# A change to a kernel

A Trainium2 kernel in raw Bass. Each change is traced through the code before it is run; then its result is given, and at the end why.

## The inputs

From the reference program:

~~~python
D_MODEL = 1024
BATCH = 1
SEQ = 256
DEPTH = 1
D_CONV = 512
CONV_GROUPS = 8
CONV_WIDTH = 3
HG_HEADS = 4
HG_KD = 128
HG_VD = 128
D_HG = HG_HEADS * HG_KD
D_MIX = D_CONV + D_HG
D_IN = 3 * D_CONV + 4 * D_HG
CHUNK = 32
PEER_HEADS = 8
N_KEYS = 128
N_EXPERTS = N_KEYS * N_KEYS
D_QUERY = 256
HALF_Q = D_QUERY // 2
PEER_TOPK = 16
TOKEN_BLOCK = 128
EPS = 1e-6
N_META = 16
GRID_W = 64
NA_WIN_ROWS = 8
NA_WIN_COLS = 16
NA_HEADS = 8
NA_HEAD_DIM = 64
NA_WIDTH = NA_HEADS * NA_HEAD_DIM
GLA_HEADS = 4
GLA_DK = 64
GLA_DV = 128
GLA_KW = GLA_HEADS * GLA_DK
GLA_VW = GLA_HEADS * GLA_DV
GLA_GATE_RANK = 16
GLA_GATE_TAU = 16.0
GLA_CHUNK = 64
MIX_WIDTH = NA_WIDTH + GLA_VW
IN_COLS = 3 * NA_WIDTH + 2 * GLA_KW + 2 * GLA_VW + 2 * GLA_GATE_RANK
D_FF = 2816
CONV_W = 3
RMS_EPS = 1e-6
_drawn_inputs = setup_inputs
def setup_inputs(seed=0):
    out = dict(first_inputs(seed))
    for name, value in second_inputs(seed + 1).items():
        if name != "x":
            out[name + "_2"] = value
    return out
def setup_inputs(seed=0):
    import zlib
    import numpy as np
    out = dict(_drawn_inputs(seed))
    spreads = {}
    factors = {'hg_lb_logits': 3.21, 'ffn_conv_b_2': 3.546}
    for name, (base, spread) in spreads.items():
        noise = np.random.default_rng([zlib.crc32(name.encode()), seed]).standard_normal(out[name].shape)
        drawn = base * np.exp(spread * noise) if base else spread * noise
        out[name] = __import__('jax').numpy.asarray(drawn.astype(out[name].dtype))
    for name, factor in factors.items():
        out[name] = (out[name] * factor).astype(out[name].dtype)
    return out
~~~

## The kernel

This version passes the check below. Parts that the changes do not touch are left out, as marked.

~~~python
import itertools
from contextlib import ExitStack
import numpy as np
import concourse.bass as bass
from concourse import mybir
ALU = mybir.AluOpType
ACT = mybir.ActivationFunctionType
AX = mybir.AxisListType
F32 = mybir.dt.float32
F32R = mybir.dt.float32r
U32 = mybir.dt.uint32
# ... lines 12 to 17 stand in the diff
NEG = -3.0e38
HALVES = (0, 1)
# ... lines 20 to 24 left out
for _name, _n in (("norm_mix", 8), ("norm_ffn", 8), ("norm_f", 8), ("conv_w", 12), ("conv_gain", 4),
                  ("lb", 8), ("hg_gain", 1), ("mix_pre", 8), ("na_gain", 4), ("bias_g", 4),
                  ("gla_gain", 1), ("mix_post", 8), ("ffn_pre", 8), ("fconv_w", 132), ("fconv_b", 44),
# ... lines 28 to 38 left out
    def by(self, name):
        self.made += 1
        assert self.at[name] == self.made, (name, self.made)
        return self.sem, 1
    def end(self):
        return self.sem, len(self.at)
class Psum:
    def __init__(self, banks):
        self.banks, self.turn, self.held, self.tiles, self.left = banks, 0, set(), {}, [None] * len(banks)
    def add(self, name, emptied, hold=False):
        while self.turn % 8 in self.held:
            self.turn += 1
        b = self.turn % 8
        self.turn += 1
        self.tiles[name] = (b, self.left[b])
        self.left[b] = emptied
        if hold:
            self.held.add(b)
    def release(self, name):
        self.held.discard(self.tiles[name][0])
# ... lines 59 to 69 left out
def eight(a):
    return a.rearrange("p (k t) -> p k t", k=8)
def grid(a):
    return a[:, :, 16:L].rearrange("p j (n c) -> p j n c", c=64)
def build(nc, xT, metaT, vec, keysT, rpb, w_in, w_out, wq, u_tab, v_tab, w_in2, up_f, up_b, w_o2,
          w_ff1, w_ff2, out):
    ctx = ExitStack()
    with ctx:
        def sb(name, shape, dt=F32):
            return ctx.enter_context(nc.sbuf_tensor(name, shape, dt))
        ring = sb("ring", [P, 8192])
        bias = sb("bias", [P, 16 * L])
        one = sb("one", [P, P])
        blk = sb("blk", [P, P])
        ident = sb("ident", [P, P])
# ... lines 85 to 89 left out
        eps = sb("eps", [P, 1])
        upz = sb("upz", [32, 512])
        ids = sb("ids", [P, 2 * P], U32)
        tix = sb("tix", [P, 2 * 256], U32)
        LOW = 25300
        deck = ctx.enter_context(ExitStack())
        arena = deck.enter_context(nc.sbuf_tensor("arena", [P, LOW], F32))
        parts1 = deck.enter_context(ExitStack())
        WH1, WL1 = (parts1.enter_context(nc.sbuf_tensor(n, [P, 4, 1024], F32R)) for n in ("wh1", "wl1"))
        XH1, XL1 = (parts1.enter_context(nc.sbuf_tensor(n, [P, 8, T], F32R)) for n in ("xh1", "xl1"))
# ... lines 100 to 109 stand in the diff
            return vecs[:, VEC[name] + i:VEC[name] + i + n]
        def cutter(at, end):
# ... lines 112 to 141 left out
        H0 = arena[:, 4352:6528].rearrange("p (k t) -> p k t", k=8)
# ... lines 143 to 149 left out
        SC = [take(2048) for _ in HALVES]
# ... lines 151 to 163 left out
        UT = eight(arena[:, 0:8 * L])
        MX = eight(arena[:, 2176:4352])
# ... lines 166 to 175 left out
        WR = eight(arena[:, 6528:6528 + 8 * L])
# ... lines 177 to 184 left out
        RS2 = take2(L)
# ... lines 186 to 190 left out
        SQN, RN = four(KEN.rearrange("p i n -> p (i n)")[:, 0:4 * L]), RS2
        MS = take2(96)
# ... lines 193 to 196 left out
        la4, pr4, eb4, ea4, sqg4, rg4 = (four(x) for x in (LA, PR, EB, EA, SQG, RG))
        OG = GV
# ... lines 199 to 212 stand in the diff
        chunks[0] = [(128, cols(w_in, 1664, 2048)[0][1])]
        chunks += [cols(w_out, 512 * j, 512 * j + 512) for j in range(2)]
# ... lines 215 to 219 left out
        v1 = w_ff1.rearrange("(k p) n -> p k n", p=P)
# ... lines 221 to 226 left out
        FIRST4, LAST4 = 9, 22
        def place_of(n):
            return n % (4 if FIRST4 <= n < LAST4 else 2)
        def slot(n):
            s = place_of(n)
            space = ring if s < 2 else high
            s %= 2
            return space[:, s * 4096:(s + 1) * 4096].rearrange("p (k n) -> p k n", k=NK)
        slot_sem = [ctx.enter_context(nc.semaphore(f"slot{i}")) for i in range(4)]
# ... lines 236 to 241 left out
        def steps(name, names):
            return Steps(ctx.enter_context(nc.semaphore(name)), names)
        def line(name):
            return ctx.enter_context(nc.semaphore(name))
        R4, R8 = range(4), range(8)
        l_x = [line(f"xin{i}") for i in R4]
        l_vec, l_key, l_up, l_bias, l_meta, l_out = (line(n) for n in ("vec", "key", "up", "rpb", "meta", "out"))
        FIRST_IN = (line("first"), 16)
        VEC_IN, KEY_IN, UP_IN, BIAS_IN, META_IN = (l_vec, 16), (l_key, 16), (l_up, 32), (l_bias, 512), (l_meta, 16)
        const = steps("const", ["eps", "one", "id0", "ident", "b0", "b1", "blk", "m0", "mask1", "io0", "iota",
# ... lines 252 to 254 left out
        class Norm:
            def __init__(self, name, squares=True, scaled=R8):
                self.sq = steps(name + "_sq", list(R8)) if squares else None
                self.sum = steps(name + "_sum", [0])
# ... lines 259 to 265 stand in the diff
        ON_POOL = (1, 5, 7)
        ml = [steps("ml_dve", [k for k in MORDER if k not in ON_POOL]), steps("ml_pool", ON_POOL)]
        front = steps("front_dve", [("xl", k) for k in R8] + [("n1", x) for x in range(3)] +
                      [(x, j) for x in "qfg" for j in R4] + ["square"] + [("n2", x) for x in range(3)])
        lower = steps("lower", ["mx", "d0", "d1", "sum", "inv", "lb", "omlb"])
# ... lines 271 to 273 left out
        q_a = steps("q_act", [(x, j) for j in R4 for x in ("e", "q")] + ["ln", "exp"])
# ... lines 275 to 332 left out
        jn_a = [steps(f"join_act{i}", ["sq", "ln", "exp"] + JP) for i in HALVES]
# ... lines 334 to 376 left out
        wo_t = steps("wo_pe", list(R8))
        wo_a = steps("wo_act", [(k, x) for k in R8 for x in ("c", "sq")])
# ... lines 379 to 401 stand in the diff
        for j in R4:
            bank.add(("q", j), q_a["q", j])
            if j == 1:
                bank.add("n1", n1.rs["col ln"])
# ... lines 406 to 595 left out
        bank.add("n4", n4.rs["ln"], hold=True)
        for k in R8:
# ... lines 598 to 615 stand in the diff
            return bank[name]
        freed = {17: lin_t["z"], 18: lin_t["gv", 3], 19: lin_t["gs", 3], 20: wo_t[3], 21: wo_t[7]}
# ... lines 618 to 622 left out
        for n, (c, _, _, last) in enumerate(jobs2):
            if last:
                freed[c] = f_lo[n]
# ... lines 626 to 628 left out
        def row_used(g):
            kind, k = GATHERS[g]
# ... lines 631 to 637 stand in the diff
            return slot(c)[:, 0:nk, 128 * j:128 * j + 128], hi, lo
        def split_high(e, n, jobs, wh, wl, made, used):
            if n >= len(jobs):
                return
            src, hi, _ = pieces(n, jobs, wh, wl)
# ... lines 643 to 648 left out
            e.activation(hi, src, ACT.Copy).then_inc(*made.by(n))
        def split_low(e, n, jobs, wh, wl, made, low):
            if n >= len(jobs):
                return
            src, hi, lo = pieces(n, jobs, wh, wl)
            e.wait_ge(*made[n])
            e.tensor_tensor(lo, src, hi, ALU.subtract).then_inc(*low.by(n))
        def multiply(e, n, b, jobs, wh, wl, low, used, H, Lo, k0, k1, ks, N, ready=None):
            _, hi, lo = pieces(n, jobs, wh, wl)
            e.wait_ge(*low[n])
            for k in range(k0, k1):
                for x, (W, X) in enumerate(((hi, H), (lo, H), (hi, Lo))):
                    if ready and x != 1:
                        e.wait_ge(*ready(k, x))
                    m = e.matmul(b[:, 0:N], W[:, k - k0, :], X[:, k, :], start=(k == 0 and x == 0),
                                 stop=(k == ks - 1 and x == 2))
            m.then_inc(*used.by(n))
# ... lines 666 to 669 left out
        def halve(e, n, sq, after):
            e.wait_ge(*after)
            for x, w in enumerate((4, 2, 1)):
                if x:
                    e.wait_ge(*front[n, x - 1])
                e.tensor_tensor(sq[:, 0:w, :], sq[:, 0:w, :], sq[:, w:2 * w, :], ALU.add).then_inc(*front.by((n, x)))
        def square_sums(e, norm, name, N, sq):
            b = fresh(e, name)
            for k in R8:
                e.wait_ge(*norm.sq[k])
                m = e.matmul(b[:, 0:N], one[:, :], sq[:, k, :], start=(k == 0), stop=(k == 7))
            m.then_inc(*norm.sum.by(0))
        def inverse_root(e, norm, name, N, rs, width):
            e.wait_ge(*norm.sum[0])
            e.activation(rs, bank[name][:, 0:N], ACT.Ln, bias=eps[:, 0:1], scale=1.0 / width).then_inc(*norm.rs.by("ln"))
            e.wait_ge(*norm.rs["ln"])
            e.activation(rs, rs, ACT.Exp, scale=-0.5).then_inc(*norm.rs.by("exp"))
        def scaled(e, norm, k, X, gain, rs, to):
            e.scalar_tensor_tensor(out=to[:, k, :], in0=X[:, k, :], scalar=V(gain, k), in1=rs, op0=ALU.mult,
                                   op1=ALU.mult).then_inc(*norm.out.by(k))
        def flip128(e, dst, src):
            n = src.shape[0]
            return e.transpose(dst, src, ident[0:n, 0:n])
# ... lines 693 to 696 left out
        def _(e):
            xv = xT.rearrange("(k p) t -> p k t", p=P)
            e.dma_start(slot(0)[:, :, 0:128], cols(w_in, 1536, 1664)[0][1]).then_inc(FIRST_IN[0], 16)
            for i in R4:
                e.dma_start(XT[:, 2 * i:2 * i + 2, :], xv[:, 2 * i:2 * i + 2, :]).then_inc(l_x[i], 16)
            for n, pieces_ in enumerate(chunks):
# ... lines 703 to 706 left out
                for off, src in pieces_:
                    k, m = src.shape[1], src.shape[2]
                    e.dma_start(slot(n)[:, 0:k, off:off + m], src).then_inc(slot_sem[place_of(n)], 16)
                if n == 6:
                    e.dma_start(KEY, keysT).then_inc(l_key, 16)
                if n == 6:
                    e.wait_ge(*const["bias0"])
                    for r in R4:
                        half, i = r % 2, r // 2
                        for h in R8:
                            src = bass.AP(rpb.tensor, (h * 7 + 3 - r) * 64 * 31 + 15, [[30, 64], [64 * 31, 4], [1, 64]])
                            dst = bi[64 * half:64 * half + 64, 2 * h + i, 16:L].rearrange("p (a c) -> p a c", c=64)
# ... lines 719 to 727 stand in the diff
            def tile1(t, name, ready=None):
                multiply(e, t, fresh(e, name), jobs1, WH1, WL1, w_lo, w_used, XH1, XL1, 0, 8, 8, T, ready)
            for j in R4:
                tile1(j, ("q", j), None if j else lambda k, x: front["xl", k] if x else xh[k])
                if j == 1:
                    b = fresh(e, "n1")
                    e.wait_ge(*const["one"])
                    e.wait_ge(*front["n1", 2])
                    e.matmul(b[:, 0:T], one[:, :], SQ[:, 0, :], start=True, stop=True)
                    for i in HALVES:
                        m = e.matmul(b[:, T + i:T + i + 1], SQ[:, 0, 128 * i:128 * i + 128], one[:, 0:1], start=True, stop=True)
                    m.then_inc(*n1.sum.by(0))
# ... lines 740 to 743 left out
            for j in R4:
                _, hi, lo = pieces(8 + j, jobs1, WH1, WL1)
                e.wait_ge(*w_lo[8 + j])
                for k in HALVES:
                    for i in HALVES:
                        tk = slice(128 * i, 128 * i + 128)
# ... lines 750 to 755 left out
            def conv_norm(j):
                b = fresh(e, ("cn", j))
                e.wait_ge(*cn_a[j, "sq"])
                e.matmul(b[:, 0:T], blk[:, :], four(CC)[:, j, :], start=True, stop=True).then_inc(*cn_t.by(j))
# ... lines 760 to 766 left out
            def recurrence():
                e.wait_ge(*const["ident"])
# ... lines 769 to 775 left out
                for i in HALVES:
                    b = fresh(e, ("at", i))
                    for h in R4:
                        tk = slice(128 * i, 128 * i + 128)
# ... lines 780 to 820 left out
            def x1_tile(j, ks):
                _, hi, lo = pieces(28 + j, jobs1, WH1, WL1)
# ... lines 823 to 860 left out
            for i in HALVES:
                tk = slice(128 * i, 128 * i + 128)
# ... lines 863 to 935 left out
            def linear():
# ... lines 937 to 1013 left out
                for h in R4:
                    b = fresh(e, ("osum", h))
                    e.wait_ge(*og_a["sq", h])
                    e.matmul(b[:, 0:L], one[:, :], sqg4[:, h, :], start=True, stop=True).then_inc(*og_t.by(("sum", h)))
            def near():
# ... lines 1019 to 1071 left out
                for j in R4:
                    m = e.matmul(b[:, 0:L], one[:, :], SQN[:, j, :], start=(j == 0), stop=(j == 3))
                m.then_inc(*nn.sum.by(0))
                yield
                yield
            braid(near(), linear())
# ... lines 1078 to 1091 stand in the diff
            e.wait_ge(*landed[20])
            e.wait_ge(*landed[21])
            for k in range(6):
                fresh(e, ("wo", k))
                out_tile(k, 0, 4)
            for k in R8:
                if k >= 6:
# ... lines 1099 to 1131 stand in the diff
                e.preload_act_table_set("natural_log_exp_and_others")
            def copy(to, src, done, scale=1.0):
                e.activation(to, src, ACT.Copy, scale=scale).then_inc(*done)
            def squares(norm, k, to, src):
                e.activation(to[:, k, :], src, ACT.Square).then_inc(*norm.sq.by(k))
            def split1(n):
                split_high(e, n, jobs1, WH1, WL1, w_hi, w_used)
            def sigmoid(x, s):
                e.activation(x, x, ACT.Ln, bias=1.0).then_inc(*s.by("ln"))
                e.wait_ge(*s["ln"])
                e.activation(x, x, ACT.Exp, scale=-1.0).then_inc(*s.by("exp"))
# ... lines 1143 to 1156 left out
            for i, (x, d) in enumerate(((e0, "d0"), (e1, "d1"))):
                e.wait_ge(*lower[d])
                e.activation(x, x, ACT.Exp).then_inc(*lower_e.by(i))
            split1(3)
            e.wait_ge(*n1.sum[0])
            for x, a, b in (("", RS1, bank["n1"][:, 0:T]), ("col ", RC1, bank["n1"][:, T:T + 2])):
                e.activation(a, b, ACT.Ln, bias=eps[:, 0:1], scale=1.0 / D).then_inc(*n1.rs.by(x + "ln"))
                e.wait_ge(*n1.rs[x + "ln"])
                e.activation(a, a, ACT.Exp, scale=-0.5).then_inc(*n1.rs.by(x + "exp"))
            for j in R4:
                split1(4 + j)
                e.wait_ge(*front["q", j])
                e.activation(four(E1)[:, j, :], bank["q", j][:, 0:T], ACT.Exp, scale=-1.0).then_inc(*q_a.by(("e", j)))
# ... lines 1170 to 1172 left out
            for j in R4:
                split1(8 + j)
                e.wait_ge(*front["f", j])
                e.activation(four(E2)[:, j, :], bank["f", j][:, 0:T], ACT.Exp, scale=-1.0).then_inc(*f_a.by(j))
# ... lines 1177 to 1180 left out
            e.activation(E3, E2, ACT.Ln).then_inc(*f_a.by("lnf"))
            e.wait_ge(*hg_v["G"])
            e.activation(DEC, g3[:, :, 31:32].rearrange("p n c -> p (n c)"), ACT.Exp).then_inc(*f_a.by("dec"))
            e.activation(E1, GG, ACT.Exp).then_inc(*f_a.by("e1"))
            split1(13)
            e.activation(E2, GG, ACT.Exp, scale=-1.0).then_inc(*f_a.by("e2"))
            e.wait_ge(*hg_v["e3"])
            e.activation(E3, E3, ACT.Exp).then_inc(*f_a.by("e3"))
# ... lines 1189 to 1192 left out
            for j in R4:
# ... lines 1194 to 1197 left out
                e.activation(four(E1)[:, j, :], bank["g", j][:, 0:T], ACT.Exp, scale=-1.0).then_inc(*g_a.by(("e", j)))
# ... lines 1199 to 1204 left out
            def cn_root(j):
                r_ = four(RS)[:, j, :]
                e.wait_ge(*cn_t[j])
                e.activation(r_, bank["cn", j][:, 0:T], ACT.Ln, bias=eps[:, 0:1],
                             scale=1.0 / 64).then_inc(*cn_a.by((j, "ln")))
# ... lines 1210 to 1237 left out
            def recurrence():
# ... lines 1239 to 1254 left out
                for half in HALVES:
# ... lines 1256 to 1258 left out
                    e.activation(E1[:, 512 * half:512 * half + 512], bank["hsum", half][:, :], ACT.Ln, bias=eps[:, 0:1],
                                 scale=1.0 / 128).then_inc(*r_a.by(("ln", half)))
# ... lines 1261 to 1278 left out
            for i in HALVES:
                tk = slice(128 * i, 128 * i + 128)
# ... lines 1281 to 1300 left out
            def join(i):
# ... lines 1302 to 1317 left out
                sq = SC[i][:, 0:8 * (c1 - c0)].rearrange("p (k t) -> p k t", k=8)
# ... lines 1319 to 1360 left out
            def linear():
# ... lines 1362 to 1423 left out
                for h in R4:
                    e.wait_ge(*og_a[h])
                    e.activation(sqg4[:, h, :], OG[:, h, :], ACT.Square).then_inc(*og_a.by(("sq", h)))
                for h in R4:
                    e.wait_ge(*og_t["sum", h])
                    e.activation(rg4[:, h, :], bank["osum", h][:, 0:L], ACT.Ln, bias=eps[:, 0:1],
                                 scale=1.0 / 128).then_inc(*og_a.by((h, "ln")))
                    e.wait_ge(*og_a[h, "ln"])
                    e.activation(rg4[:, h, :], rg4[:, h, :], ACT.Exp, scale=-0.5).then_inc(*og_a.by((h, "exp")))
            def near():
# ... lines 1434 to 1439 left out
                for i, h in IH:
                    if (i, h) == (1, 3):
                        e.wait_ge(*na_v["meta sub"])
                        e.activation(P3s[0], P3s[0], ACT.Exp).then_inc(*ex_a.by("meta e"))
                    if h % 2:
                        yield
                def exps(x):
# ... lines 1447 to 1451 left out
                    e.activation(P3s[i][:, h, :], P3s[i][:, h, :], ACT.Exp, bias=MS[:, 32 * i + h:32 * i + h + 1],
                                 accum_out=MS[:, 32 * i + 8 + h:32 * i + 9 + h]).then_inc(*ex_a.by((i, h)))
# ... lines 1454 to 1471 left out
                e.activation(SQN, MX[:, 0:4, :], ACT.Square).then_inc(*pr_a.by("squares"))
                yield
                yield
                inverse_root(e, nn, "nn", L, RN, 512)
# ... lines 1476 to 1478 left out
            e.wait_ge(*og_v[3, "gate"])
# ... lines 1480 to 1501 stand in the diff
                copy(YH[:, k, :], YT[k % 2], y_a.by(("h", k)))
            def gelu(k):
                yg = CV2[2 * (k % 2) + 1]
                e.wait_ge(*ff_v[k, 1, 2])
                e.activation(yg, yg, ACT.Gelu_apprx_tanh).then_inc(*y_a.by(("g", k)))
            for t, (k, g) in enumerate(TG):
                split2(t + 3)
                if g == 0:
                    if k >= 2:
                        y_high(k - 2)
                    if k >= 1:
# ... lines 1513 to 1547 stand in the diff
                split_low(e, n, jobs1, WH1, WL1, w_hi, w_lo)
            split1(0)
            e.wait_ge(*VEC_IN)
            for k in R8:
                e.wait_ge(*xh[k])
                e.scalar_tensor_tensor(out=XL1[:, k, :], in0=XT[:, k, :], scalar=V("norm_mix", k), in1=XH1[:, k, :],
                                       op0=ALU.mult, op1=ALU.subtract).then_inc(*front.by(("xl", k)))
            split1(1)
            halve(e, "n1", SQ, n1.sq[7])
# ... lines 1557 to 1563 left out
            e.tensor_tensor(t4, e0, e1, ALU.add).then_inc(*lower.by("sum"))
            e.wait_ge(*lower["sum"])
# ... lines 1566 to 1571 left out
            def by_root(x, j, n):
                if n == 0:
                    e.wait_ge(*n1.rs["exp"])
# ... lines 1575 to 1580 left out
            for j in R4:
                by_root("f", j, 4 + j)
                split1(8 + j)
                if j == 0:
                    e.wait_ge(*q_a["exp"])
                    e.tensor_tensor(Q, Q, E1, ALU.mult).then_inc(*hg_v.by("q"))
            e.wait_ge(*f_a["exp"])
# ... lines 1588 to 1728 left out
                e.tensor_scalar(cy, cx, 4, None, ALU.logical_shift_right).then_inc(*sel.by((h, "hi")))
# ... lines 1730 to 1732 left out
                e.tensor_scalar(cy, cx, 15, None, ALU.bitwise_and).then_inc(*sel.by((h, "lo")))
# ... lines 1734 to 1761 left out
                e.tensor_reduce(sm, gt, AX.X, ALU.add).then_inc(*gate_v.by((h, "sum")))
# ... lines 1763 to 1858 left out
                    e.tensor_scalar(LA, LA, 1.0 / 16, None, ALU.mult).then_inc(*dk_v.by("scale"))
# ... lines 1860 to 1932 left out
            def near():
# ... lines 1934 to 1943 left out
                for i, h in IH:
# ... lines 1945 to 1951 left out
                    if (i, h) == (1, 6):
                        e.wait_ge(*ex_a["meta e"])
                        e.tensor_reduce(sm0, p0, AX.X, ALU.add).then_inc(*na_v.by("meta sum"))
                        e.wait_ge(*na_v["meta sum"])
# ... lines 1956 to 1979 left out
                def value(x):
# ... lines 1981 to 1983 left out
                    e.tensor_copy(MX[:, j, t0:t0 + 128], bank["val", i, j][:, 0:128]).then_inc(*in_v.by(("val", i, h)))
# ... lines 1985 to 2003 left out
                e.wait_ge(*nn.rs["exp"])
                for j in R4:
                    scaled(e, nn, j, MX, "na_gain", RN, MX)
                yield
# ... lines 2008 to 2027 stand in the diff
                e.tensor_tensor(YL[:, k, :], YT[k % 2], YH[:, k, :], ALU.subtract).then_inc(*y_v.by(("l", k)))
            def y_mult(k):
                e.wait_ge(*y_a["g", k])
                e.tensor_tensor(YT[k % 2], CV2[2 * (k % 2)], CV2[2 * (k % 2) + 1], ALU.mult).then_inc(*y_v.by(("m", k)))
            for t, (k, g) in enumerate(TG):
                split2(t + 3)
# ... lines 2034 to 2036 left out
                    if k >= 1:
                        y_mult(k - 1)
# ... lines 2039 to 2061 stand in the diff
                if after:
                    e.wait_ge(*const[after])
                e.memset(ap, value).then_inc(*const.by(name))
            constant("eps", eps[:, :], EPS)
            constant("one", one[:, :], 1.0, "eps")
            constant("id0", ident[:, :], 0.0, "one")
            e.wait_ge(*const["id0"])
            e.affine_select(out=ident[:, :], in_=ident[:, :], compare_op=ALU.not_equal, fill=1.0, base=0,
                            pattern=[[-1, P]], channel_multiplier=1).then_inc(*const.by("ident"))
# ... lines 2071 to 2098 left out
            for half in HALVES:
                for r in R4:
                    v = bi[64 * half:64 * half + 64, :, 16 + 64 * r:80 + 64 * r]
                    e.affine_select(out=v[:, :, 0:48], in_=v[:, :, 0:48], compare_op=ALU.is_ge, fill=NEG, base=8,
                                    pattern=[[0, 16], [1, 48]], channel_multiplier=-1).then_inc(*later.by(("b", half, r, 0)))
                    e.wait_ge(*later["b", half, r, 0])
                    e.affine_select(out=v[:, :, 16:64], in_=v[:, :, 16:64], compare_op=ALU.is_ge, fill=NEG, base=-9,
                                    pattern=[[0, 16], [-1, 48]], channel_multiplier=1).then_inc(*later.by(("b", half, r, 1)))
                    e.wait_ge(*later["b", half, r, 1])
# ... lines 2108 to 2130 left out
            for i, d in ID:
# ... lines 2132 to 2138 left out
                if i:
                    cm, st, base = (1, -64, 0) if d == 0 else (-1, 64, 63)
                    e.affine_select(out=v, in_=v, compare_op=ALU.is_ge, fill=0.0, base=base,
                                    pattern=[[0, 4], [st, 2], [0, 64]], channel_multiplier=cm).then_inc(*am_g.by((i, d, 1)))
# ... lines 2143 to 2164 stand in the diff
    import concourse.bacc as _bacc
    from concourse.bass_utils import run_bass_kernel_spmd as _run
# ... lines 2167 to 2171 left out
    arrays = {
        "xT": np.ascontiguousarray(g["x"][0].T),
# ... lines 2174 to 2191 left out
~~~

## The check

Each version is built for the chip and then run in the instruction-level simulator with its race detector on. The run must end, and the outputs must be finite and agree with the reference within bounds. A version can fail by a data race, a semaphore race, a deadlock, NaN or inf, wrong values, a read of memory that it has not written, or a refusal by the build. The simulator fills memory that was never written with NaN and refuses most reads of bytes that still belong to an earlier tile.

## Change 1, to the kernel above

~~~diff
--- before.py
+++ after.py
@@ -12,6 +12,7 @@
 P = 128
 T = 256
 L = 272
+F0, LF = 14, 258
 NK = 8
 D = 1024
 EPS = 1e-6
@@ -100,10 +101,10 @@
         parts1.close()
         high = deck.enter_context(nc.sbuf_tensor("high", [P, 12288], F32))
         deck.close()
-        UH, UL = (sb(n, [P, 8, L], F32R) for n in ("uh", "ul"))
-        YH, YL = (sb(n, [P, 22, L], F32R) for n in ("yh", "yl"))
+        UH, UL = (sb(n, [P, 8, LF], F32R) for n in ("uh", "ul"))
+        YH, YL = (sb(n, [P, 22, T], F32R) for n in ("yh", "yl"))
         WH2, WL2 = (sb(n, [P, 4, 1024], F32R) for n in ("wh", "wl"))
-        left = sb("left", [P, 4884])
+        left = sb("left", [P, 3872])
         ps = [ctx.enter_context(nc.psum_tensor(f"ps{i}", [P, 512], F32)) for i in range(8)]
         bank = Psum(ps)
         def V(name, i, n=1):
@@ -199,14 +200,19 @@
         SQ3 = eight(PP)
         P3s = [PM[0:16, 0:128].rearrange("p (h t) -> p h t", h=8)]
         P3s += [bi.rearrange("p (h i) t -> p i h t", i=2)[:, i, :, :] for i in HALVES]
-        H1, U3 = eight(bias[:, 0:8 * L]), eight(bias[:, 8 * L:16 * L])
-        PAD = [left[:, 274 * i:274 * i + 274] for i in range(4)]
-        CV2 = [left[:, 1096 + L * i:1096 + L * i + L] for i in range(4)]
-        YT = [left[:, 2184 + L * i:2184 + L * i + L] for i in HALVES]
-        RS4 = left[:, 4612:4884]
-        SQ5 = eight(left[:, 0:8 * L])
-        ZR, SQ4 = eight(left[:, 0:8 * L]), eight(left[:, 8 * L:16 * L])
-        OUT = ring[:, 0:2048].rearrange("p (i d) -> p i d", i=2)
+        H1, U3 = eight(bias[:, 0:8 * LF]), eight(bias[:, 8 * LF:16 * LF])
+        WRF, SQ3F, UTF, H0F = (x[:, :, F0:L] for x in (WR, SQ3, UT, H0))
+        CV2 = [left[:, T * i:T * i + T] for i in range(4)]
+        YT = [left[:, 1024 + T * i:1024 + T * i + T] for i in HALVES]
+        SQ5 = eight(left[:, 1536:1536 + 8 * LF])
+        RS4 = left[:, 3600:3600 + LF]
+        H1N = left[:, 1536:3584].rearrange("p (i d) -> p i d", i=2)
+        GROW = bias[:, 8 * LF:8 * LF + 1024]
+        DGN = [bias[:, 8 * LF + 1024 + 128 * k:8 * LF + 1152 + 128 * k] for k in range(8)]
+        ZG = [[bias[:, 8 * LF + 1024 + 512 * i:8 * LF + 1536 + 512 * i] for i in HALVES],
+              [left[:, 512 + 512 * i:1024 + 512 * i] for i in HALVES]]
+        JUNK = left[:, 0:512]
+        SS, BS, RZ = left[:, 3860:3864], left[:, 3864:3866], left[:, 3866:3868]
         def cols(w, n0, n1):
             return [(0, w.rearrange("(k p) n -> p k n", p=P)[:, 0:NK, n0:n1])]
         chunks = [cols(w_in, 512 * j, 512 * j + 512) for j in (3, 4, 5, 6, 0, 1, 2)]
@@ -259,7 +265,7 @@
                 self.rs = steps(name + "_rs", ["ln", "exp", "col ln", "col exp"] if name == "n1" else ["ln", "exp"])
                 self.out = steps(name + "_out", list(scaled)) if scaled else None
         n1, n2 = (Norm(n, scaled=None) for n in ("n1", "n2"))
-        nj0, nj1, n4, n5, n6 = (Norm(n) for n in ("nj0", "nj1", "n4", "n5", "n6"))
+        nj0, nj1, n4, n5 = (Norm(n) for n in ("nj0", "nj1", "n4", "n5"))
         nn = Norm("nn", squares=False, scaled=range(4))
         MORDER = (0, 1, 4, 5, 6, 7, 2, 3)
         xh, mh = steps("xh", list(R8)), steps("mh", MORDER)
@@ -379,23 +385,28 @@
         h1_s = [steps("h1_even", (0, 2, 4, 6)), steps("h1_odd", (1, 3, 5, 7))]
         uh = steps("uh", list(R8))
         ul = [steps("ul_even", (0, 2, 4, 6)), steps("ul_odd", (1, 3, 5, 7))]
-        pad0 = steps("pad0", [(q, x) for q in R4 for x in HALVES])
-        jobs2 = [(8, (0, 2, 1, 3))] * 11 + [(8, (0, 1, 2, 3)), (8, (0, 1, 2, 3)), (6, (0, 1, 2, 3))] * 2
-        jobs2 = [(LAST4 + c, nk, j, x == 3) for c, (nk, js) in enumerate(jobs2) for x, j in enumerate(js)]
+        jobs2 = [(LAST4 + c, 8, j, x == 3) for c in range(11) for x, j in enumerate((0, 2, 1, 3))]
+        BACK = LAST4 + 11
+        jobs2 += [(BACK + 3 * n + c, 2, j, j == m - 1) for n in HALVES for c, m in enumerate((4, 4, 3)) for j in range(m)]
         NJ = len(jobs2)
         f_hi, f_lo, f_used = (steps(n, list(range(NJ))) for n in ("f_hi", "f_lo", "f_used"))
         TG = [(k, g) for k in range(22) for g in HALVES]
-        ff_a = steps("ff_act", [(k, g, x) for k, g in TG for x in ("pad", "tap")])
+        ff_a = steps("ff_act", TG)
         ff_v = steps("ff_dve", [(k, g, x) for k, g in TG for x in (1, 2)])
         y_a = steps("y_act", [x for p in range(1, 24) for x in
                               ([("h", p - 2)] if p >= 2 else []) + ([("g", p - 1)] if p <= 22 else [])])
         y_v = steps("y_dve", [x for p in range(1, 24) for x in
                               ([("l", p - 2)] if p >= 2 else []) + ([("m", p - 1)] if p <= 22 else [])])
-        z_a = steps("z_act", [(k, x) for k in R8 for x in ("c", "sq")])
-        o_s = [steps("o_even", (0, 2, 4, 6)), steps("o_odd", (1, 3, 5, 7))]
-        out_t = steps("out_pe", [(i, c) for i in HALVES for c in HALVES])
-        out_a = steps("out_act", HALVES)
-        out_v = steps("out_dve", HALVES)
+        IC = [(i, c) for i in HALVES for c in HALVES]
+        ht_t, ht_a = steps("turn_h1_pe", IC), steps("turn_h1_act", IC)
+        gr_a = steps("gain_act", [("d", k) for k in R8] + [("row", c) for c in HALVES])
+        gr_t = steps("gain_pe", HALVES)
+        z_t = steps("z_pe", [0])
+        z_a = steps("z_act", [("sq", 0, 0), ("b", 0), ("sq", 1, 0), ("b", 1), ("sq", 0, 1), ("ln", 0), ("exp", 0),
+                              ("sq", 1, 1), ("ln", 1), ("exp", 1)])
+        out_v = steps("out_dve", [("zg", 0, 0), ("zg", 1, 0), ("zg", 0, 1), ("out", 0, 0), ("out", 0, 1), ("zg", 1, 1),
+                                  ("out", 1, 0), ("out", 1, 1)])
+        GAIN_AT, GAIN_PE = 8, 18
         def two(a, b):
             for x, _ in zip(a, b):
                 yield x
@@ -598,18 +609,16 @@
             bank.add(("wo", k), wo_a[k, "sq"])
         bank.release("n4")
         bank.add("n5", n5.rs["ln"])
-        for k, g in TG:
-            bank.add(("ff", k, g), ff_a[k, g, "pad"])
-        bank.add("n6", n6.rs["ln"], hold=True)
-        for half in HALVES:
-            for j in R4:
-                bank.add(("z", 4 * half + j), z_a[4 * half + j, "sq"], hold=True)
-            for j in R4:
-                bank.release(("z", 4 * half + j))
-        bank.release("n6")
-        for i in HALVES:
-            for c in HALVES:
-                bank.add(("out", i, c), out_a[i] if c else out_v[i])
+        for x in IC:
+            bank.add(("ht",) + x, ht_a[x])
+        for t, (k, g) in enumerate(TG):
+            bank.add(("ff", k, g), ff_v[k, g, 2])
+            if t == GAIN_PE:
+                for c in HALVES:
+                    bank.add(("row", c), gr_a["row", c])
+        for n in HALVES:
+            for i in HALVES:
+                bank.add(("z", i, n), out_v["zg", i, n], hold=True)
         def fresh(e, name):
             if bank.before(name) is not None:
                 e.wait_ge(*bank.before(name))
@@ -631,7 +640,7 @@
             return dot[k] if kind == "u" else acc_v[k] if k in ON_DVE else pay_t[k]
         def pieces(n, jobs, wh, wl):
             c, nk, j, _ = jobs[n]
-            if c == 2:
+            if c == 2 or c >= BACK:
                 hi, lo = (x[:, n % 4, :].rearrange("p (k n) -> p k n", n=512) for x in (wh, wl))
                 return slot(c)[:, 2 * j:2 * j + 2, :], hi, lo
             hi, lo = (x[:, n % 4, 0:128 * nk].rearrange("p (k n) -> p k n", n=128) for x in (wh, wl))
@@ -719,9 +728,9 @@
                             e.dma_start(dst, src).then_inc(l_bias, 16)
             for i in HALVES:
                 for c in HALVES:
-                    e.wait_ge(*(out_a if c else out_v)[i])
+                    e.wait_ge(*out_v["out", i, c])
                     e.dma_start(out[128 * i:128 * i + 128, 512 * c:512 * c + 512],
-                                OUT[:, i, 512 * c:512 * c + 512]).then_inc(l_out, 16)
+                                H1N[:, i, 512 * c:512 * c + 512]).then_inc(l_out, 16)
             e.wait_ge(l_out, 64)
         @block.tensor
         def _(e):
@@ -1078,14 +1087,14 @@
             sums = fresh(e, "n4")
             def add_square(norm, sums, k, at, sq):
                 e.wait_ge(*at[k, "sq"])
-                m = e.matmul(sums[:, 0:L], one[:, :], sq[:, k, :], start=(k == 0), stop=(k == 7))
+                m = e.matmul(sums[:, 0:LF], one[:, :], sq[:, k, :], start=(k == 0), stop=(k == 7))
                 if k == 7:
                     m.then_inc(*norm.sum.by(0))
             def out_tile(k, first, last):
                 for c in range(first, last):
                     if k == 0:
                         e.wait_ge(*(nn.out[c] if c < 4 else og_v[c - 4, "out"]))
-                    m = e.matmul(bank["wo", k][:, 0:L], slot(20 + k // 4)[:, c, 128 * (k % 4):128 * (k % 4) + 128], MX[:, c, :],
+                    m = e.matmul(bank["wo", k][:, 0:LF], slot(20 + k // 4)[:, c, 128 * (k % 4):128 * (k % 4) + 128], MX[:, c, F0:L],
                                  start=(c == 0), stop=(c == 7))
                 if last == 8:
                     m.then_inc(*wo_t.by(k))
@@ -1099,33 +1108,50 @@
                     fresh(e, ("wo", k))
                 out_tile(k, 0 if k >= 6 else 4, 8)
                 if k:
-                    add_square(n4, sums, k - 1, wo_a, SQ3)
-            add_square(n4, sums, 7, wo_a, SQ3)
-            square_sums(e, n5, "n5", L, SQ5)
-            def tile2(n, b, H, Lo, k0, k1, ks, ready=None):
-                multiply(e, n, b, jobs2, WH2, WL2, f_lo, f_used, H, Lo, k0, k1, ks, L, ready)
+                    add_square(n4, sums, k - 1, wo_a, SQ3F)
+            add_square(n4, sums, 7, wo_a, SQ3F)
+            square_sums(e, n5, "n5", LF, SQ5)
+            for i, c in IC:
+                b = fresh(e, ("ht", i, c))
+                for k in R4:
+                    m = flip128(e, b[:, 128 * k:128 * k + 128], H1[:, 4 * c + k, 2 + 128 * i:130 + 128 * i])
+                m.then_inc(*ht_t.by((i, c)))
             for t, (k, g) in enumerate(TG):
-                tile2(t, fresh(e, ("ff", k, g)), UH, UL, 0, 8, 8, None if t else lambda k, x: ul[k % 2][k] if x else uh[k])
-            sums = fresh(e, "n6")
+                multiply(e, t, fresh(e, ("ff", k, g)), jobs2, WH2, WL2, f_lo, f_used, UH, UL, 0, 8, 8, LF,
+                         None if t else lambda k, x: ul[k % 2][k] if x else uh[k])
+                if t == GAIN_PE:
+                    for c in HALVES:
+                        b = fresh(e, ("row", c))
+                        for k in range(4 * c, 4 * c + 4):
+                            e.wait_ge(*gr_a["d", k])
+                            m = e.matmul(b[:, 128 * (k % 4):128 * (k % 4) + 128], one[:, :], DGN[k], start=True, stop=True)
+                        m.then_inc(*gr_t.by(c))
+            def back(n, i, t, x):
+                _, hi, lo = pieces(t, jobs2, WH2, WL2)
+                tk = slice(128 * i, 128 * i + 128)
+                for k in HALVES:
+                    q = 2 * x + k
+                    if n == 0 and i == 0:
+                        e.wait_ge(*y_v["l", q])
+                    for Y, W in ((YH, hi), (YH, lo), (YL, hi)):
+                        m = e.matmul(bank["z", i, n][:, :], Y[:, q, tk], W[:, k, :], start=(q == 0 and Y is YH and W is hi),
+                                     stop=(q == 21 and Y is YL))
+                return m
             t = 44
-            for half in HALVES:
-                for c, (k0, k1) in enumerate(((0, 8), (8, 16), (16, 22))):
-                    for j in R4:
-                        z = 4 * half + j
-                        b = fresh(e, ("z", z)) if c == 0 else bank["z", z]
-                        tile2(t, b, YH, YL, k0, k1, 22, (lambda k, x: y_v["l", k] if x else y_a["h", k]) if not half and not j else None)
-                        t += 1
-                        if c == 2 and z:
-                            add_square(n6, sums, z - 1, z_a, SQ4)
-            add_square(n6, sums, 7, z_a, SQ4)
-            for i in HALVES:
-                for c in HALVES:
-                    b = fresh(e, ("out", i, c))
-                    for k in range(4 * c, 4 * c + 4):
-                        if i == 0:
-                            e.wait_ge(*o_s[k % 2][k])
-                        m = flip128(e, b[:, 128 * (k % 4):128 * (k % 4) + 128], H1[:, k, 16 + 128 * i:144 + 128 * i])
-                    m.then_inc(*out_t.by((i, c)))
+            for n in HALVES:
+                for i in HALVES:
+                    fresh(e, ("z", i, n))
+                for x in range(8 if n else 11):
+                    e.wait_ge(*f_lo[t])
+                    back(n, 0, t, x)
+                    back(n, 1, t, x).then_inc(*f_used.by(t))
+                    t += 1
+            for x in (8, 9, 10):
+                e.wait_ge(*f_lo[NJ - 11 + x])
+                m = back(1, 0, NJ - 11 + x, x)
+            m.then_inc(*z_t.by(0))
+            for x in (8, 9, 10):
+                back(1, 1, NJ - 11 + x, x).then_inc(*f_used.by(NJ - 11 + x))
         @block.scalar
         def _(e):
             def exp_and_log():
@@ -1480,22 +1506,21 @@
             e.wait_ge(*og_t["sum", 3])
             for k in R8:
                 e.wait_ge(*wo_t[k])
-                copy(WR[:, k, :], bank["wo", k][:, 0:L], wo_a.by((k, "c")))
-                e.activation(SQ3[:, k, :], bank["wo", k][:, 0:L], ACT.Square).then_inc(*wo_a.by((k, "sq")))
-            inverse_root(e, n4, "n4", L, RS2, D)
+                copy(WRF[:, k, :], bank["wo", k][:, 0:LF], wo_a.by((k, "c")))
+                e.activation(SQ3F[:, k, :], bank["wo", k][:, 0:LF], ACT.Square).then_inc(*wo_a.by((k, "sq")))
+            inverse_root(e, n4, "n4", LF, RS2[:, 0:LF], D)
             def split2(n):
                 split_high(e, n, jobs2, WH2, WL2, f_hi, f_used)
-            e.wait_ge(*h1_s[0][6])
-            e.wait_ge(*h1_s[1][7])
             split2(0)
             for k in R8:
                 e.wait_ge(*h1_s[k % 2][k])
                 squares(n5, k, SQ5, H1[:, k, :])
-            inverse_root(e, n5, "n5", L, RS4, D)
+                if k == 3:
+                    split2(1)
+            inverse_root(e, n5, "n5", LF, RS4, D)
             for k in R8:
                 e.wait_ge(*n5.out[k])
                 copy(UH[:, k, :], U3[:, k, :], uh.by(k))
-            split2(1)
             split2(2)
             def y_high(k):
                 e.wait_ge(*y_v["m", k])
@@ -1513,35 +1538,50 @@
                         gelu(k - 1)
                 q = 2 * (k % 2) + g
                 idx = 22 * g + k
+                if t < 4:
+                    i, c = IC[t]
+                    e.wait_ge(*ht_t[i, c])
+                    copy(H1N[:, i, 512 * c:512 * c + 512], bank["ht", i, c][:, :], ht_a.by((i, c)))
+                if GAIN_AT <= t < GAIN_AT + 8:
+                    copy(DGN[t - GAIN_AT], ident[:, :], gr_a.by(("d", t - GAIN_AT)), V("ffn_post", t - GAIN_AT))
+                if GAIN_PE < t <= GAIN_PE + 2:
+                    c = t - GAIN_PE - 1
+                    e.wait_ge(*gr_t[c])
+                    copy(GROW[:, 512 * c:512 * c + 512], bank["row", c][:, :], gr_a.by(("row", c)))
                 e.wait_ge(*f_used[t])
-                e.wait_ge(*(ff_v[k - 2, g, 2] if k >= 2 else pad0[q, 1]))
-                copy(PAD[q][:, 1:273], bank["ff", k, g][:, 0:L], ff_a.by((k, g, "pad")))
-                e.wait_ge(*ff_a[k, g, "pad"])
                 if k >= 2:
                     e.wait_ge(*y_v["m", k - 2])
-                e.activation(CV2[q], PAD[q][:, 0:L], ACT.Identity, scale=V("fconv_w", idx),
-                             bias=V("fconv_b", idx)).then_inc(*ff_a.by((k, g, "tap")))
+                e.activation(CV2[q], bank["ff", k, g][:, 1:257], ACT.Identity, scale=V("fconv_w", idx),
+                             bias=V("fconv_b", idx)).then_inc(*ff_a.by((k, g)))
             y_high(20)
             gelu(21)
             y_high(21)
             exp_and_log()
+            for t in range(44, 55):
+                split2(t + 3)
+            def z_square(i, n):
+                e.activation(JUNK, bank["z", i, n][:, :], ACT.Square,
+                             accum_out=SS[:, 2 * i + n:2 * i + n + 1]).then_inc(*z_a.by(("sq", i, n)))
+            e.wait_ge(*f_used[54])
             e.wait_ge(*y_v["l", 21])
-            t = 44
-            for half in HALVES:
-                for c in range(3):
-                    for j in R4:
-                        split2(t + 3)
-                        z = 4 * half + j
-                        if c == 2:
-                            e.wait_ge(*f_used[t])
-                            copy(ZR[:, z, :], bank["z", z][:, 0:L], z_a.by((z, "c")))
-                            e.activation(SQ4[:, z, :], bank["z", z][:, 0:L], ACT.Square).then_inc(*z_a.by((z, "sq")))
-                        t += 1
-            inverse_root(e, n6, "n6", L, RS4, D)
-            e.wait_ge(*f_lo[NJ - 1])
             for i in HALVES:
-                e.wait_ge(*out_t[i, 1])
-                copy(OUT[:, i, 512:1024], bank["out", i, 1][:, :], out_a.by(i))
+                if i:
+                    e.wait_ge(*z_a["b", 0])
+                z_square(i, 0)
+                e.wait_ge(*z_a["sq", i, 0])
+                e.activation(BS[:, i:i + 1], SS[:, 2 * i:2 * i + 1], ACT.Identity, bias=eps[:, 0:1],
+                             scale=1.0 / D).then_inc(*z_a.by(("b", i)))
+            for t in range(55, NJ):
+                split2(t + 3)
+            for i in HALVES:
+                e.wait_ge(*(f_used[NJ - 1] if i else z_t[0]))
+                e.wait_ge(*(z_a["exp", 0] if i else z_a["b", 1]))
+                z_square(i, 1)
+                e.wait_ge(*z_a["sq", i, 1])
+                e.activation(RZ[:, i:i + 1], SS[:, 2 * i + 1:2 * i + 2], ACT.Ln, bias=BS[:, i:i + 1],
+                             scale=1.0 / D).then_inc(*z_a.by(("ln", i)))
+                e.wait_ge(*z_a["ln", i])
+                e.activation(RZ[:, i:i + 1], RZ[:, i:i + 1], ACT.Exp, scale=-0.5).then_inc(*z_a.by(("exp", i)))
         @block.vector
         def _(e):
             def split1(n):
@@ -2008,20 +2048,20 @@
             braid(near(), linear())
             e.wait_ge(*n4.rs["exp"])
             for k in R8:
-                scaled(e, n4, k, WR, "mix_post", RS2, UT)
+                scaled(e, n4, k, WRF, "mix_post", RS2[:, 0:LF], UTF)
                 if k % 2:
                     e.wait_ge(*n4.out[k - 1])
-                    e.tensor_tensor(H1[:, k - 1, :], H0[:, k - 1, :], UT[:, k - 1, :], ALU.add).then_inc(*h1_s[0].by(k - 1))
+                    e.tensor_tensor(H1[:, k - 1, :], H0F[:, k - 1, :], UTF[:, k - 1, :], ALU.add).then_inc(*h1_s[0].by(k - 1))
             def split2(n):
                 split_low(e, n, jobs2, WH2, WL2, f_hi, f_lo)
             split2(0)
+            split2(1)
             e.wait_ge(*n5.rs["exp"])
             for k in R8:
                 scaled(e, n5, k, H1, "ffn_pre", RS4, U3)
                 if k % 2:
                     e.wait_ge(*uh[k - 1])
                     e.tensor_tensor(UL[:, k - 1, :], U3[:, k - 1, :], UH[:, k - 1, :], ALU.subtract).then_inc(*ul[0].by(k - 1))
-            split2(1)
             split2(2)
             def y_low(k):
                 e.wait_ge(*y_a["h", k])
@@ -2039,23 +2079,36 @@
                 q = 2 * (k % 2) + g
                 idx = 22 * g + k
                 for i in (1, 2):
-                    e.wait_ge(*(ff_a[k, g, "tap"] if i == 1 else ff_v[k, g, 1]))
-                    e.scalar_tensor_tensor(out=CV2[q], in0=PAD[q][:, i:i + L], scalar=V("fconv_w", 44 * i + idx),
-                                           in1=CV2[q], op0=ALU.mult, op1=ALU.add).then_inc(*ff_v.by((k, g, i)))
+                    e.wait_ge(*(ff_a[k, g] if i == 1 else ff_v[k, g, 1]))
+                    y = CV2[q][:, 0:T + 1 - i]
+                    e.scalar_tensor_tensor(out=y, in0=bank["ff", k, g][:, 1 + i:LF], scalar=V("fconv_w", 44 * i + idx),
+                                           in1=y, op0=ALU.mult, op1=ALU.add).then_inc(*ff_v.by((k, g, i)))
             y_low(20)
             y_mult(21)
             y_low(21)
-            for t in range(44, NJ):
+            def gained(i, n):
+                e.tensor_tensor(ZG[n][i], bank["z", i, n][:, :], GROW[:, 512 * n:512 * n + 512],
+                                ALU.mult).then_inc(*out_v.by(("zg", i, n)))
+            def ended(i, c):
+                y = H1N[:, i, 512 * c:512 * c + 512]
+                e.wait_ge(*out_v["zg", i, c])
+                e.scalar_tensor_tensor(out=y, in0=ZG[c][i], scalar=RZ[:, i:i + 1], in1=y, op0=ALU.mult,
+                                       op1=ALU.add).then_inc(*out_v.by(("out", i, c)))
+            for t in range(44, 56):
                 split2(t + 3)
-            e.wait_ge(*n6.rs["exp"])
-            for k in R8:
-                scaled(e, n6, k, ZR, "ffn_post", RS4, U3)
-                if k % 2:
-                    e.wait_ge(*n6.out[k - 1])
-                    e.tensor_tensor(H1[:, k - 1, :], H1[:, k - 1, :], U3[:, k - 1, :], ALU.add).then_inc(*o_s[0].by(k - 1))
+            e.wait_ge(*f_used[54])
+            e.wait_ge(*gr_a["row", 1])
+            gained(0, 0)
+            split2(59)
+            gained(1, 0)
+            for t in range(57, NJ):
+                split2(t + 3)
             for i in HALVES:
-                e.wait_ge(*out_t[i, 0])
-                e.tensor_copy(OUT[:, i, 0:512], bank["out", i, 0][:, :]).then_inc(*out_v.by(i))
+                e.wait_ge(*(f_used[NJ - 1] if i else z_t[0]))
+                gained(i, 1)
+                e.wait_ge(*z_a["exp", i])
+                ended(i, 0)
+                ended(i, 1)
         @block.gpsimd
         def _(e):
             def constant(name, ap, value, after=None):
@@ -2143,22 +2196,12 @@
                     e.wait_ge(*am_g[i, d, 1])
             for k in (1, 3, 5, 7):
                 e.wait_ge(*n4.out[k])
-                e.tensor_tensor(H1[:, k, :], H0[:, k, :], UT[:, k, :], ALU.add).then_inc(*h1_s[1].by(k))
+                e.tensor_tensor(H1[:, k, :], H0F[:, k, :], UTF[:, k, :], ALU.add).then_inc(*h1_s[1].by(k))
                 e.wait_ge(*h1_s[1][k])
             for k in (1, 3, 5, 7):
                 e.wait_ge(*uh[k])
                 e.tensor_tensor(UL[:, k, :], U3[:, k, :], UH[:, k, :], ALU.subtract).then_inc(*ul[1].by(k))
                 e.wait_ge(*ul[1][k])
-            e.wait_ge(*n5.sum[0])
-            for q, p in enumerate(PAD):
-                e.memset(p[:, 0:1], 0.0).then_inc(*pad0.by((q, 0)))
-                e.wait_ge(*pad0[q, 0])
-                e.memset(p[:, 273:274], 0.0).then_inc(*pad0.by((q, 1)))
-                e.wait_ge(*pad0[q, 1])
-            for k in (1, 3, 5, 7):
-                e.wait_ge(*n6.out[k])
-                e.tensor_tensor(H1[:, k, :], H1[:, k, :], U3[:, k, :], ALU.add).then_inc(*o_s[1].by(k))
-                e.wait_ge(*o_s[1][k])
 def _col(a):
     return np.ascontiguousarray(np.asarray(a).reshape(-1, P).T)
 def kernel(**inputs):
~~~

### Trace

1. The diff in order.
- `F0, LF = 14, 258`: the FFN keeps columns 14..271.
- Allocation: UH/UL shrink to 8x258, YH/YL to 22x256, `left` to 3872 words.
- Views: H1, U3, CV2, YT, SQ5, RS4, H1N, GROW, DGN, ZG, JUNK, SS, BS, RZ are recut. PAD, ZR, SQ4 and OUT go.
- Semaphores: n6, pad0, o_s, out_t, out_a go; ht_t, ht_a, gr_a, gr_t, z_t come; jobs2 has 66 jobs, and ff_a, z_a, out_v are relisted.
- Banks: four "ht", two "row", four held "z" tiles; "ff" is emptied by DVE.
- `pieces`: back jobs take two row groups of 512 columns.
- Sync stores H1N. PE turns H1, builds gain rows, and runs the back product token-major.
- ACT: early split2(0), H1N, DGN and GROW copies, z squares. DVE: conv taps from PSUM, `gained`, `ended`. Pool: padding and final adds removed.

2. Space. Words from the deck base: UH 0..2064, UL ..4128, YH ..9760, YL ..15392, WH2 ..19488, WL2 ..23584, left ..27456. The earlier end was 29396, so the total shrinks. Inside `left`: CV2 0..1024, YT ..1536, SQ5 1536..3600, RS4 3600..3858, SS 3860, BS 3864, RZ 3866..3868. All fit in 3872.

3. Convolution. Is the column shift right? Token n sits at global column 16+n, local 2+n, and needs locals 1+n, 2+n, 3+n. Tap 0 reads `bank[...][:, 1:257]`. Tap 1 reads 2:258 into 256 outputs. Tap 2 reads 3:258, 255 columns, into `CV2[q][:, 0:T + 1 - i]` = 0:255. The last token has no right neighbour, which matches the old zero pad. The left neighbour of token 0 is local 1, the real meta column 15. ACT waits f_used[t], tap 1 waits ff_a, tap 2 waits ff_v 1; the bank is emptied at ff_v 2, which follows ACT's read too. One PSUM input is legal on VectorE. This agrees.

4. Overlap with old arena data. UH now covers UT shifted, and UL starts at 2064, inside UT's k=7 row (1904..2176). Who still reads UT? DVE and Pool adds, signalled by h1_s. ACT waits every `h1_s[k % 2][k]` before finishing the squares, n5.sum follows those, and n5.out and uh follow n5.sum. UH and UL writes are therefore after all UT reads. YH over H0 and WR comes later still.

5. The removed waits `h1_s[0][6]` and `h1_s[1][7]`. split2(0) now writes WH2 slot 0, words 15392..16416, while DVE may be in `scaled(e, n4, ...)` reading WRF (6528..8704) and RS2. split2(1) writes 16416..17440 at k=3, and SQ5 starts at word 25120. WR, UT (0..2176) and H0 (4352..6528) are clear of those. SQ3 was consumed by PE before n4.sum. RS2 comes from `take2(L)`, whose start is in lines left out, so this one address stays open.

6. Reuse of bias. U3 is 2064..4128, GROW 2064..3088, DGN 3088..4112, and bias has 4352. ACT writes DGN at t=8..15 after waiting f_used[0..7]; PE job 0 waited all uh and ul, so U3's readers have finished. PE reads DGN after gr_a["d",k] at t=18; ACT copies rows at t=19 and 20 after gr_t. ones^T times diag(gain) gives the gain on each column in every partition. gr_a order d0..d7, row0, row1 matches the list.

7. H1N. PE finishes the n5 sums before the turns. ACT waited n5.sum in `inverse_root`, then waits ht_t, so writing H1N over SQ5 is ordered. The slice 2+128i..130+128i ends at 258. H1's writers are covered by n5.sq.

8. Bank rotation. ht occupies positions -4..-1, ff0..18 are 0..18, rows 19 and 20, ff19 is 21. ff4 waits ht_a[0,0], made by ACT at t=0 without needing ff4. ff25, at 27, waits gr_a["row",0], made at t=19. z tiles follow ff43 in four distinct banks; z(0,0) follows ff36. No cycle.

9. Back jobs. 44 + 22 = 66. For n=0, x=0..10 use jobs 44..54, q=0..21. `wh[:, n % 4, :]` is 1024 words = 2x512, and the slot slice is [128,2,512]. Start only at q=0, YH, hi; stop at q=21, YL. The i=0 pass waits `y_v["l", q]`, which follows y_a h. For n=1, jobs 55..62 run in the loop, then 63,64,65 for i=0, then i=1 with f_used 63..65. Slots 3,0,1 are distinct, so keeping three live is sound. f_used order holds.

10. Split streams. ACT: 0,1,2, then 3..46, 47..57, then 58..65. DVE: 0,1,2, 3..46, 47..58, then 59, then 60..65. Does DVE's 58 lock up? It waits ACT's f_hi[58], issued after f_used[54] and the first squares; PE's job 54 needs f_lo[54], earlier. No cycle. 59 needs f_used[55], which PE reaches unaided.

11. Tail buffers. JUNK is CV2[0..1]; ACT waited y_v["l",21]. Each repeat of JUNK is preceded by a z_a wait. ZG[1] spans 512..1536, disjoint from JUNK, and its old readers are done before y_low(21). ZG[0] replaces DGN after f_used[54]. z_a and out_v issue in their listed orders. The root uses SS1/D + SS0/D + eps, then exp(-0.5 ln), correct. `ended` waits its zg and exp i. Stores wait out_v["out",i,c].

12. Same PSUM bank on two engines. For n=0, DVE waited f_hi[58], after ACT had waited z_a["sq",1,0], so reads are serial. For n=1, both wait z_t[0]: ACT runs `z_square(0, 1)` and DVE runs `gained(0, 1)` on bank z(0,1) with nothing between them. Likewise for z(1,1). The Trainium skill's PSUM page says that two engines reading one bank and quadrant at once collide on silicon. Both accesses are reads, so values do not conflict as data; whether the simulator's detector counts read against read is not shown. PE meanwhile writes z(1,1), another bank.

13. Operands. The DGN copy is an ACTIVATE with a [128,1] scale; the ScalarE page allows a pointer scale. Back matmuls write 512 columns, one bank. Even counts 258 and 512 are kept.

14. Weighing. Arithmetic, counts and waits close. Two doubts remain: RS2's unseen address, and the read-read pair of step 12, a hardware hazard but not a memory-order fault in the usual sense. The riskiest new access otherwise is DGN/GROW over U3, closed by `e.wait_ge(*f_used[t])`. The forecast is a pass, with a PSUM or RS2 race as the chief alternative.

Verdict before the run: it passes the check (chance of passing: 66 in 100).

### Result

The version failed with a data race.

~~~text
PsumBankConflict: PSUM bank conflict (core 0): Activation READ(ps1) and the earlier DVE READ(ps1) both use PSUM bank 1, partitions 0-31, and nothing orders them: the earlier instruction is DVE instruction #1629 and engine Activation is only synchronized with DVE instructions through #1628.
Prior Instruction I-9649 : DVE TensorTensor wait:S[z_pe]>=1 out=[dt.float32@left_set+512:[[3872, 128], [1, 512]]] in=[dt.float32@ps1_set:[[512, 128], [1, 512]], dt.float32@bias_set+2576:[[4352, 128], [1, 512]]] op=AluOpType.mult  update:S[out_dve]++1
Current Instruction I-6965 : ACT Activation wait:S[z_act]>=4 out=[dt.float32@left_set:[[3872, 128], [1, 512]], dt.float32@left_set+3861:[[3872, 128], [1, 1]]] in=[dt.float32@ps1_set:[[512, 128], [1, 512]], 0, 1, 0] func=ActivationFunctionType.Square  update:S[z_act]++1
~~~

## Trying a fix

Step 12 found this: the pair on ps1 is DVE's `gained(0, 1)`, which waits only for z_pe>=1, and ACT's `z_square(0, 1)`, which waits for z_act>=4. `gained` has to follow the square; the same line also mends z(1,1).

~~~diff
--- before.py
+++ after.py
@@ -2106,4 +2106,5 @@
             for i in HALVES:
                 e.wait_ge(*(f_used[NJ - 1] if i else z_t[0]))
+                e.wait_ge(*z_a["sq", i, 1])
                 gained(i, 1)
                 e.wait_ge(*z_a["exp", i])
~~~

DVE now reads z(0,1) and z(1,1) only after ACT's square of the same bank has completed. ACT waits for no out_v step, so no cycle arises, and no semaphore count or space changes. The n = 0 reads are already ordered through f_hi[58]. What remains is the tail that the stop left unchecked: the root, the final adds, the stores and the output values. Their counts and addresses close, so a pass is likely. Chance of passing: 89 in 100.

The patched version passed the check.

The pass confirms that one added wait orders both pairs, z(0,1) and z(1,1), and that no second fault lay behind them in the simulator; the patched version was not run on a chip. It cures the fault. It gives up the overlap of each `gained(i, 1)` with ACT's square of the same bank, which was the fault itself, and keeps the rest of the change. DVE's own wait on PE stays, though the new one implies it.

## Why change 1 failed

The Trainium skill's PSUM page decides the case: no two engines may access one bank and quadrant at once, reads against reads included. It gives `PSUM_COLLISION`, status 1004 and mostly wrong data for the readers. A chip would be harmed if the reads overlap, which is likely as one PE step releases both.

Before the change ACT alone read the "z" banks, and DVE worked on the copy in ZR. The "out" banks were split, c = 1 to ACT and c = 0 to DVE.

The trace in hindsight. Step 12 found the exact pair, "with nothing between them", then let it go with "values do not conflict as data". The page it cited says that colliding readers mostly get wrong data, so that ground fails. What it left open was only whether the simulator's detector counts a read against a read, and the run shows that it does. Step 14 repeated the error by calling this "not a memory-order fault in the usual sense" and forecasting a pass.

Step 11 is loose on one point: the old readers of `ZG[1]` are not all done before `y_low(21)`, since `y_low(21)` itself reads `YT[1]`, which `ZG[1][1]` covers. That reuse is still ordered, because PE waits for `y_v["l", 21]` before it reaches the `z_t` step that DVE waits for.

The n=0 half of step 12 holds: DVE's job 58 waits for ACT's split, issued after the wait on `z_a["sq", 1, 0]`. The other doubt, RS2's address in step 5, was not what the message reported. The patched version leaves those lines alone and passed.

To carry over. When a change makes ScalarE and VectorE both read a matmul result straight from PSUM, check that a wait, direct or through other steps, orders the two reads wherever they touch the same bank and the same 32-partition quadrant, because a shared wait on PE does not order them and two reads collide too.
